# A change to a kernel

A Trainium2 kernel in Tile. Each change is traced through the code before it is run; then its result is given, and at the end why.

## The inputs

From the reference program:

~~~python
D_MODEL = 1024
BATCH = 1
SEQ = 256
DEPTH = 2
GRID_W = 64
CTX_LEN = 256
D_MIX = D_MODEL
HEAD_DIM = 64
POOL_GROUPS = 4
POOL_WINDOWS = (2, 4, 8, 16)
POOL_DIM = D_MIX // 4
POOL_GROUP_DIM = POOL_DIM // POOL_GROUPS
NA_HEADS = (D_MIX - POOL_DIM) // 2 // HEAD_DIM
NA_DIM = NA_HEADS * HEAD_DIM
NA_KH = 8
NA_KW = 16
RET_HEADS = (D_MIX - POOL_DIM - NA_DIM) // HEAD_DIM
RET_DIM = RET_HEADS * HEAD_DIM
RET_CHUNK = 128
D_FF = 2816
CONV_W = 3
ROPE_BASE = 10000.0
ROT_QUARTER = HEAD_DIM // 4
EPS = 1e-6
NEG_INF = -1e30
IN_SIZES = (POOL_DIM, NA_DIM, NA_DIM, NA_DIM, RET_DIM, RET_DIM, RET_DIM, RET_DIM)
IN_DIM = sum(IN_SIZES)
SPLIT_POINTS = tuple(int(s) for s in np.cumsum(IN_SIZES)[:-1])
GROUP_WIDTH = D_MODEL // 2
GROUP_HEADS = GROUP_WIDTH // HEAD_DIM
RW_HEADS = GROUP_HEADS
RW_DIM = GROUP_WIDTH
DECAY_LORA = 64
AAA_LORA = 64
GATE_LORA = 128
RW_GN_EPS = 64e-5
MLA_HEADS = GROUP_HEADS
MLA_NOPE = HEAD_DIM
MLA_ROPE = HEAD_DIM // 2
MLA_V = HEAD_DIM
TOP_K = 2
def setup_inputs(seed=0):
    out = dict(first_inputs(seed))
    for name, value in second_inputs(seed + 1).items():
        if name != "x":
            out[name + "_2"] = value
    return out
def setup_inputs(seed=0):
    import zlib
    import numpy as np
    out = dict(_drawn_inputs(seed))
    spreads = {}
    factors = {'na_rpb': 5.777, 'ret_gn_g': 3.933, 'mla_qnorm_0_2': 3.989, 'rw_lnx_b_0_2': 2.743}
    for name, (base, spread) in spreads.items():
        noise = np.random.default_rng([zlib.crc32(name.encode()), seed]).standard_normal(out[name].shape)
        drawn = base * np.exp(spread * noise) if base else spread * noise
        out[name] = __import__('jax').numpy.asarray(drawn.astype(out[name].dtype))
    for name, factor in factors.items():
        out[name] = (out[name] * factor).astype(out[name].dtype)
    return out
~~~

## The kernel

This version passes the check below. Parts that the changes do not touch are left out, as marked.

~~~python
from contextlib import ExitStack
import numpy as np
import concourse.bass as bass
import concourse.tile as tile
from concourse import mybir
from concourse._compat import with_exitstack
F32 = mybir.dt.float32
F32R = mybir.dt.float32r
AF = mybir.ActivationFunctionType
OP = mybir.AluOpType
AX = mybir.AxisListType
PSUM = bass.MemoryType.PSUM
P = 128
D = 1024
KT = 8
S = 256
DFF = 2816
NF = DFF // P
NEG = -1e30
MLA_STEPS = 1.4
MODS_FIRST = (0, 2, 3), (1, 4, 5)
# ... lines 22 to 28 stand in the diff
    ("norm2_g", 16), ("conv_w", 264), ("conv_b", 88), ("final_g", 8),
    ("norm_mix_0_2", 8), ("shift_mu_0_2", 14), ("rw_w0_0_2", 4), ("rw_a0_0_2", 4), ("rw_kk_0_2", 4),
    ("rw_ka_0_2", 4), ("rw_rk_0_2", 4), ("rw_lnx_g_0_2", 4), ("rw_lnx_b_0_2", 4), ("mla_qnorm_0_2", 2),
    ("mla_kvnorm_0_2", 1), ("norm_ffn_0_2", 8), ("norm_mix_1_2", 8), ("norm_ffn_1_2", 8), ("final_norm_2", 8),
)
VOFF = {}
_o = 0
for _n, _c in VECS:
    VOFF[_n] = _o
    _o += _c
NVEC = _o
def _const_parts():
# ... lines 41 to 44 left out
    out["mean"] = np.full((P, P), 1.0 / D, f)
# ... lines 46 to 121 left out
GROUPS = {
    "com": ("ident", "mean", "blk", "msel"),
# ... lines 124 to 130 left out
class Rwkv:
    def __init__(self, b, r, k, v, wa, gd, w2a2, g2):
        self.b, self.nc, self.mp = b, b.nc, b.mp
# ... lines 134 to 138 left out
    def padded(self, dst, src, g, ts):
        for par in range(2):
            rows = slice(64 * par, 64 * par + 64)
            self.nc.gpsimd.tensor_copy(dst[rows, par::2], src[rows, 2 * g:2 * g + 2, ts])
# ... lines 143 to 149 left out
    def decays(self):
# ... lines 151 to 154 left out
        for j in range(4):
# ... lines 156 to 158 left out
            nc.scalar.activation(sg[:, j], ps[:, :S], AF.Sigmoid, bias=b.v("rw_w0_0_2", j))
            nc.scalar.activation(a[:, j], ps[:, S:], AF.Sigmoid, bias=b.v("rw_a0_0_2", j))
# ... lines 161 to 164 left out
        nc.scalar.activation(flat(e0), flat(cum), AF.Exp, scale=-c0)
        nc.scalar.activation(flat(em), flat(cum), AF.Exp, scale=c0)
        nc.scalar.activation(flat(e1), flat(e1), AF.Exp, scale=-c0)
# ... lines 168 to 170 left out
    def removal(self):
        nc, b = self.nc, self.b
        TT = nc.vector.tensor_tensor
        k = self.k
        kn = self.kn = self.T4("kn")
        for j in range(4):
            nc.scalar.activation(kn[:, j], k[:, j], AF.Copy, scale=b.v("rw_kk_0_2", j))
        sq = self.T4("em")
        nc.scalar.activation(flat(sq), flat(kn), AF.Square)
        for j in range(0, 4, 2):
            nr = b.head_rstd(flat(sq[:, j:j + 2]), 512, None, 1e-12)
            TT(flat(kn[:, j:j + 2]), flat(kn[:, j:j + 2]), nr, op=OP.mult)
    def keys(self):
        nc, b = self.nc, self.b
        TT = nc.vector.tensor_tensor
# ... lines 186 to 188 left out
        for j in range(4):
            t = b.t2k()
            nc.scalar.activation(t[:, :S], a[:, j], AF.Identity, scale=b.v("rw_ka_0_2", j), bias=oka[:, j:j + 1])
            TT(k[:, j], k[:, j], t[:, :S], op=OP.mult)
        bb, kd = a, kn
        TT(flat(bb), flat(kn), flat(a), op=OP.mult)
        TT(flat(bb), flat(bb), flat(self.em), op=OP.mult)
        TT(flat(kd), flat(kn), flat(self.e1), op=OP.mult)
        self.bb, self.kd = bb, kd
    def blocks(self):
        nc, b, mp = self.nc, self.b, self.mp
# ... lines 200 to 207 left out
        for tt in range(2):
            ts = slice(tt * P, tt * P + P)
            for g in range(2):
# ... lines 211 to 213 left out
                t = b.t2k().rearrange("p (h t) -> p h t", h=4)
# ... lines 215 to 221 left out
    def mask(self, m):
        return self.b.c(m)[:, None, :].to_broadcast([P, 4, P])
    def inverses(self):
        nc, b, mp = self.nc, self.b, self.mp
        TT = nc.vector.tensor_tensor
# ... lines 227 to 231 left out
        for i in range(15):
            m = 15 - i
            t3 = tmp[:, :m * (i + 1)].rearrange("p (a b) -> p a b", b=i + 1)
            TT(t3, nt[:, i, i + 1:, None].to_broadcast([P, m, i + 1]),
               xx[:, 0, i:i + 1, :i + 1].to_broadcast([P, m, i + 1]), op=OP.mult)
# ... lines 237 to 243 left out
    def queries(self):
        nc, b = self.nc, self.b
        TT = nc.vector.tensor_tensor
        r, k, v = self.r, self.k, self.v
        kb, bon = self.em, self.cum
        TT(flat(bon), flat(r), flat(k), op=OP.mult)
        TT(flat(kb), flat(k), flat(self.em), op=OP.mult)
        TT(flat(r), flat(r), flat(self.e0), op=OP.mult)
        for j in range(4):
            nc.scalar.activation(bon[:, j], bon[:, j], AF.Copy, scale=b.v("rw_rk_0_2", j))
# ... lines 254 to 269 left out
    def group(self, g, yt):
        nc, b, mp = self.nc, self.b, self.mp
        TT = nc.vector.tensor_tensor
# ... lines 273 to 278 left out
        mb = b.c("mb16").rearrange("p (b j) -> p b j", b=8)[:, None].to_broadcast([P, 4, 8, 16])
# ... lines 280 to 282 left out
        for tt in range(2):
# ... lines 284 to 303 left out
            for m, dst in ((0, x), (1, xt)):
                nc.gpsimd.tensor_tensor(dst.rearrange("p h (b j) -> p h b j", b=8),
                                        self.xc[:, m, s0:s0 + 4, None, :].to_broadcast([P, 4, 8, 16]), mb, op=OP.mult)
# ... lines 307 to 327 left out
            nc.scalar.activation(tmt, each(lambda o, i: mm(o, ml[:, i], xt[:, i])), AF.Copy, scale=-1.0)
# ... lines 329 to 332 left out
            for par in range(2):
                rows = slice(64 * par, 64 * par + 64)
                nc.scalar.activation(wz[rows, par::2], ps[rows, :S].rearrange("p (j t) -> p j t", j=2), AF.Copy, scale=-1.0)
# ... lines 336 to 339 left out
            for c in range(2):
# ... lines 341 to 362 left out
                if ch < 3:
# ... lines 364 to 367 left out
                    TT(sg_, s3, self.el[:, 2 * g:2 * g + 2, ch:ch + 1].to_broadcast([P, 2, 64]), op=OP.mult)
# ... lines 369 to 382 left out
class Build:
    def __init__(self, ctx, tc, I, taps=None, upto=None):
        self.ctx, self.tc, self.nc, self.I = ctx, tc, tc.nc, I
# ... lines 386 to 390 left out
        self.cp = ctx.enter_context(tc.tile_pool(name="cp", bufs=1, reuse_waits="tile"))
# ... lines 392 to 394 left out
        self.eps = self.mk(self.cp, [P, 1], F32, "eps")
        nc.vector.memset(self.eps, 1e-6)
    def mk(self, pool, shape, dt=F32, tag=None, bufs=None):
        self.n += 1
        kw = {} if bufs is None else {"bufs": bufs}
        return pool.tile(shape, dt, name=f"{tag}_{self.n}", tag=tag, **kw)
    def psum(self, bufs):
        self.px = ExitStack()
        self.psb = bufs
        self.ps = self.px.enter_context(self.tc.tile_pool(name=f"ps{bufs[0]}", bufs=1, space=PSUM, reuse_waits="tile"))
    def mmps(self):
        return self.mk(self.ps, [P, 512], F32, "mm", self.psb[0])
    def smps(self):
        return self.mk(self.ps, [P, 512], F32, "sm", self.psb[1])
    def t2k(self):
        return self.mk(self.wk, [P, 512], F32, "t2k", self.nt2k)
    def c(self, name):
        return self.cs[name]
# ... lines 413 to 424 left out
    def v(self, name, i, n=1):
        o = VOFF[name]
        return self.V[:, o + i:o + i + n]
# ... lines 428 to 461 left out
    def fm(self, units, c0, act, t0, n, M=P):
        ah, al = act
        ps = self.mmps()
# ... lines 465 to 468 left out
    def side(self, ws, act, ns):
        ah, al = act
        ps = [self.mmps() for _ in ws]
# ... lines 472 to 477 left out
    def tm(self, units, c0, n, act, t0, M=P):
        ah, al = act
        ps = self.mmps()
# ... lines 481 to 484 left out
    def rstd(self, src, kts, n, ones, eps, lead=None):
        nc = self.nc
        nt = n // P
        lead = kts - 2 if lead is None else lead
        self.warm(3)
        ps = self.smps()
        r = self.mk(self.wk, [P, 8], F32, "rs", 1)
        total = self.mk(self.wk, [P, n], F32, "ssq", 1) if lead else None
        for k in range(kts):
            sq = self.t2k()
            nc.scalar.activation(sq[:, :n], src[:, k, :n], AF.Square)
            if k == (kts - 3 if lead else 1):
                nc.scalar.activation(r[:, 4:5], sq[:, :1], AF.Sqrt)
            if k < lead:
                if k:
                    nc.gpsimd.tensor_tensor(total, total, sq[:, :n], op=OP.add)
                else:
                    nc.gpsimd.tensor_copy(total, sq[:, :n])
                continue
            for i, x in enumerate((total, sq) if lead and k == lead else (sq,)):
                for t in range(nt):
                    nc.tensor.matmul(ps[:, t:t + 1], x[:, t * P:t * P + P], ones[:, :1],
                                     start=k == lead and i + t == 0, stop=k == kts - 1 and t == nt - 1)
        self.warm(2, sq[:, :P])
        nc.scalar.activation(r[:, :nt], ps[:, :nt], AF.Sqrt, bias=eps)
        nc.vector.reciprocal(r[:, :nt], r[:, :nt])
        out = self.smps()
        self.spread(out, r[:, :nt])
        self.warm(3, r[:, :nt])
        return out
    def warm(self, n, w=None):
        w = self.c("ident") if w is None else w
        ps = self.smps()
        for _ in range(n):
            self.nc.tensor.matmul(ps[:w.shape[1], :S], w, self.com[:, :S], start=True, stop=True)
    def head_rstd(self, sq, n, eps, floor=None):
# ... lines 521 to 523 left out
        for t in range(nt):
            nc.tensor.matmul(ps[:, 2 * t:2 * t + 2], sq[:, t * P:t * P + P], self.c("blk")[:, ::64],
                             start=True, stop=True)
        r = self.mk(self.wk, [P, 8], F32, "hr", 2)
        nc.scalar.activation(r[:, :2 * nt], ps[:, :2 * nt], AF.Sqrt, **({} if eps is None else {"bias": eps}))
        if floor is not None:
            nc.vector.tensor_scalar(r[:, :2 * nt], r[:, :2 * nt], floor, None, op0=OP.max)
        nc.vector.reciprocal(r[:, :2 * nt], r[:, :2 * nt])
        for t in range(nt):
            for hd in range(2):
                c = 2 * t + hd
                nc.tensor.matmul(out[64 * hd:64 * hd + 64, t * P:t * P + P], r[:, c:c + 1].to_broadcast([P, 64]),
                                 self.c("ident"), start=True, stop=True)
        return out
    def spread(self, out, cols):
        for t in range(cols.shape[1]):
            self.nc.tensor.matmul(out[:, t * P:t * P + P], cols[:, t:t + 1].to_broadcast([P, P]), self.c("ident"),
                                  start=True, stop=True)
    def first_rstd(self, h):
        nc = self.nc
        ps = self.smps()
        for k in range(KT):
            sq = self.t2k()
            nc.scalar.activation(sq, h[:, k], AF.Square)
            nc.tensor.matmul(ps, self.c("mean"), sq, start=k == 0, stop=k == KT - 1)
        self.warm(4)
        r = self.mk(self.wk, [P, 512], F32, "ssq", 1)
        nc.scalar.activation(r, ps, AF.Sqrt, bias=self.eps)
        nc.vector.reciprocal(r, r)
        return r
    def modnorm(self, h, act, streams, gs, sh, rs=None, first=None):
        nc = self.nc
        n = S * len(streams)
        rs = rs if rs is not None else self.rstd(h, KT, n, self.c("mean"), self.eps)
        ah, al = act
        for k in range(KT):
            xm = self.t2k()
            if first:
                first(k)
            for i, s in enumerate(streams):
                sl = slice(i * S, i * S + S)
                nc.vector.scalar_tensor_tensor(xm[:, sl], h[:, k, sl], gs[s][:, k:k + 1], rs[:, sl],
                                               op0=OP.mult, op1=OP.mult)
                if sh is None:
                    nc.scalar.copy(ah[:, k, sl], xm[:, sl])
                    nc.vector.tensor_tensor(al[:, k, sl], xm[:, sl], ah[:, k, sl].bitcast(F32), op=OP.subtract)
                else:
                    nc.scalar.activation(ah[:, k, sl], xm[:, sl], AF.Identity, bias=sh[s][:, k:k + 1])
                    nc.vector.scalar_tensor_tensor(al[:, k, sl], xm[:, sl], sh[s][:, k:k + 1],
                                                   ah[:, k, sl].bitcast(F32), op0=OP.add, op1=OP.subtract)
# ... lines 574 to 586 left out
    def mods(self, l, groups):
        nc = self.nc
        for grp in groups:
            m = self.m4[self.m4i % 2]
            self.m4i += 1
            for i, ch in enumerate(grp):
                ps = self.mmps()
# ... lines 594 to 610 left out
    def mods_v(self, l, chunks, ns):
        nc = self.nc
        for ch in chunks:
# ... lines 614 to 626 left out
            for s in range(ns):
                for j in range(3):
                    nc.tensor.matmul(ps[:, 3 * s + j:3 * s + j + 1], acc[s][:, j * P:j * P + P], self.c("mean")[:, :1],
# ... lines 630 to 656 left out
    def decay(self, l, h, cross):
# ... lines 658 to 660 left out
        e, t = self.t2k(), self.t2k()
        if cross:
            nc.scalar.activation(e, self.c("dist"), AF.Exp, scale=f, bias=self.lgb[:, 12 * l + h:12 * l + h + 1])
            nc.scalar.activation(t, self.c("dist"), AF.Exp, scale=self.lgn[:, 12 * l + 6 + h:12 * l + 7 + h],
                                 bias=self.lgb[:, 12 * l + 6 + h:12 * l + 7 + h])
# ... lines 666 to 675 left out
    def weights_t(self, scores, nkt):
# ... lines 677 to 679 left out
        for qt, sc in enumerate(scores):
            nm = self.mk(self.wk, [P, 1], F32, "nm", 4)
            nc.vector.tensor_reduce(nm, sc, axis=AX.X, op=OP.max, negate=True)
            pr = self.t2k()
            sm = self.mk(self.wk, [P, 1], F32, "sum", 4)
            nc.scalar.activation(pr[:, :n], sc, AF.Exp, bias=nm, accum_out=sm)
            nc.vector.reciprocal(sm, sm)
# ... lines 687 to 692 left out
    def pool_mix(self, l, p_t, out, ns):
        nc, I = self.nc, self.I
        ex = ExitStack()
        pp = ex.enter_context(self.tc.tile_pool(name=f"pool{l}", bufs=1, reuse_waits="tile"))
# ... lines 697 to 699 left out
        nc.gpsimd.tensor_copy(av[:, 0, 0, 0:1], self.late)
# ... lines 701 to 705 left out
        for gp in range(2):
# ... lines 707 to 714 left out
            m = self.t2k()
# ... lines 716 to 718 left out
            nc.scalar.activation(out[:, gp, :n], ps[:, :n], AF.Copy, scale=self.v("pool_scale", 2 * l + gp))
        ex.close()
    def rot(self, ps, dst, scale):
        nc = self.nc
        raw, t1 = self.t2k(), self.t2k()
        nc.scalar.activation(raw[:, :S], ps, AF.Copy, scale=scale)
# ... lines 725 to 728 left out
        nc.vector.tensor_tensor(dst, t1[:, :S], t1[:, S:], op=OP.add)
    def retention(self, l, hp, rq, rk, rv, gate, ns):
# ... lines 731 to 754 left out
        d = self.last(self.headnorm(ops, n, self.eps))
        nc.vector.tensor_scalar(d[:, :n], d[:, :n], self.v("ret_gn_g", 3 * l + hp), None, op0=OP.mult)
        nc.vector.tensor_tensor(gate, d[:, :n], gate, op=OP.mult)
    def headnorm(self, ops, n, eps, narrow=False):
        nc = self.nc
        y, d = self.t2k(), self.t2k()
        nc.scalar.activation(y[:, :n], ops[:, :n], AF.Copy, scale=1.0 / 64)
# ... lines 762 to 765 left out
        nc.scalar.activation(y[:, :n], d[:, :n], AF.Square, scale=0.125)
        if narrow:
            r = self.head_rstd(y, n, eps)
            yield
        else:
# ... lines 771 to 773 left out
            r = self.t2k()
            nc.scalar.activation(r[:, :n], ps[:, :n], AF.Sqrt, bias=eps)
            nc.vector.reciprocal(r[:, :n], r[:, :n])
        nc.vector.tensor_tensor(d[:, :n], d[:, :n], r[:, :n], op=OP.mult)
        return d
    def neighborhood(self, l, hp, naq, nak, nav, out, ns):
        nc, I = self.nc, self.I
        raw = self.mk(self.wk, [P, 2, 2, 4, 64], F32, "t4k", T4K)
        src = I["rpb"]
        if l == 0 and hp == 0:
            nc.gpsimd.tensor_copy(raw[:, :, 0, 0, 0], self.late.to_broadcast([P, 2]))
# ... lines 785 to 789 left out
        mb = self.c("nmask")[:, None, :].to_broadcast([P, 8, 64])
        ops = self.smps()
        heads = []
        for par in range(2):
            bm = self.t2k()
            nc.gpsimd.tensor_tensor(bm.rearrange("p (q i k) -> p q i k", q=2, i=4),
                                    raw[:, :, par, :, ::-1],
                                    self.c("nmask")[:, None, None, :].to_broadcast([P, 2, 4, 64]), op=OP.add)
# ... lines 798 to 816 left out
    def layer_a(self, l):
        nc, tc, I = self.nc, self.tc, self.I
        ns = 2 if l == 0 else 1
        N = 2 * S
        NX = ns * S
        ex = ExitStack()
        ap_ = ex.enter_context(tc.tile_pool(name=f"act{l}", bufs=1, reuse_waits="tile"))
        self.wk = ex.enter_context(tc.tile_pool(name=f"wk{l}", bufs=2, reuse_waits="tile"))
# ... lines 825 to 831 left out
        rs = self.first_rstd(h) if l == 0 else self.rstd(h, KT, N, self.c("mean"), self.eps)
        if l == 0:
# ... lines 834 to 838 left out
            self.weights(sx, "wpS", (7, 1), 1536, 768)
# ... lines 840 to 857 left out
        self.late = gs[0][:, 0:1]
        self.modnorm(h, act, (0, 1), gs, sh, rs)
        mx = ExitStack()
        mp = mx.enter_context(tc.tile_pool(name=f"mix{l}", bufs=1, reuse_waits="tile"))
        def tok(w, n, ntt, dst):
            w = self.load_w(w, KT, n)
            for tt in range(ntt):
                ps = self.tm(w, 0, n, act, tt * P)
                nc.scalar.copy(dst[:, tt], ps[:, :n])
# ... lines 867 to 876 left out
        first = dict(zip(lead, self.side(first, act, [{0: NX, 6: NX, 12: NX}.get(i, N) for i in lead])))
        pairs = [qk[:2], qk[2:]]
        def pool():
            with tc.tile_pool(name=f"p{l}", bufs=1, reuse_waits="tile") as pp:
# ... lines 881 to 883 left out
        def near(hp):
# ... lines 885 to 888 left out
            nc.scalar.activation(q[:, :NX], feat(hp, NX)[:, :NX], AF.Copy, scale=0.125)
# ... lines 890 to 894 left out
        def keep(hp):
# ... lines 896 to 903 left out
            nc.scalar.activation(rk[:, S:], ps[:, S:N], AF.Copy, scale=0.125)
# ... lines 905 to 929 left out
        self.modnorm(h, act, tuple(range(ns)), gs, sh)
        first = self.side(first, act, (NX,) * 3)
        fx = ExitStack()
        fp = fx.enter_context(tc.tile_pool(name=f"ffn{l}", bufs=1, reuse_waits="tile"))
# ... lines 934 to 941 left out
        for half in range(2):
# ... lines 943 to 951 left out
            for ft in range(0, KT, 2):
                ws = [self.load_w(I["w_down"][l, ft + i][:, half * HT:(half + 1) * HT], HT, P) for i in range(2)]
                ps = self.side(ws, (gh, gl), (NX, NX)) if ft == 0 else (self.fm(w, 0, (gh, gl), 0, NX) for w in ws)
# ... lines 955 to 960 left out
        rs = self.leave() if l else None
        ex.close()
        return rs
    def conv(self, l, ps, f, ns):
        nc = self.nc
        n = ns * S
        u = self.t2k()
        wv = lambda j: self.v("conv_w", (l * 3 + j) * 44 + f)
        nc.scalar.activation(u[:, :n], ps[:, :n], AF.Identity, bias=self.v("conv_b", l * 44 + f), scale=wv(1))
# ... lines 970 to 979 left out
    def weights(self, pool_ctx, name, bufs, slot=1536, sub=1536, side=None):
        self.slot, self.sub = slot, sub
        self.wp = pool_ctx.enter_context(self.tc.tile_pool(name=name, bufs=2, side=side, reuse_waits="tile"))
        self.wbufs = bufs
        self.extra = None
        self.nload = 0
    def raw(self):
        n = self.wbufs[0]
        if self.extra:
            self.nload += 1
            pool, m = self.extra
# ... lines 991 to 994 left out
        nc, I = self.nc, self.I
# ... lines 996 to 998 left out
    def block1(self):
        nc, I = self.nc, self.I
        bx = ExitStack()
        self.weights(bx, "wpA", (3,6),1536,768)
        self.bp = bx.enter_context(self.tc.tile_pool(name="bpA", bufs=1, reuse_waits="tile"))
# ... lines 1004 to 1013 left out
        nc.vector.tensor_scalar(self.lgb, self.lg, float(S), None, op0=OP.mult)
        self.mods_setup()
        rs = self.layer_a(0)
        if self.upto != "a0":
            rs, enter = self.layer_a(1)
            return rs, enter, bx
        bx.close()
    def leave(self):
        nc = self.nc
        self.warm(3)
        ps = self.smps()
        r = self.mk(self.wk, [P, 8], F32, "rs", 1)
        total = self.mk(self.wk, [P, 2 * S], F32, "ssq", 1)
        h = self.h
        for k in range(KT):
            sq = self.t2k()
            hk = self.h[:, k, :S]
            nc.scalar.activation(sq[:, :S], hk, AF.Square)
            nc.scalar.activation(sq[:, S:], hk, AF.Square, scale=self.v("final_g", k))
            if k == KT - 3:
                nc.scalar.activation(r[:, 4:5], sq[:, :1], AF.Sqrt)
            if k == 0:
                nc.gpsimd.tensor_copy(total, sq)
            elif k < KT - 2:
                nc.gpsimd.tensor_tensor(total, total, sq, op=OP.add)
            for x in {KT - 2: (total, sq), KT - 1: (sq,)}.get(k, ()):
                for t in range(4):
                    nc.tensor.matmul(ps[:, t:t + 1], x[:, t * P:t * P + P], self.c("mean")[:, :1],
                                     start=x is total and t == 0, stop=k == KT - 1 and t == 3)
        r1, r2 = r[:, :2], r[:, 2:4]
        self.warm(2, sq[:, :P])
        nc.scalar.activation(r1, ps[:, :2], AF.Sqrt, bias=self.eps)
        nc.vector.reciprocal(r1, r1)
        out = self.smps()
        self.spread(out, r1)
        self.warm(1, r1)
        nc.vector.tensor_tensor(r2, r1, r1, op=OP.mult)
        nc.vector.tensor_tensor(r2, r2, ps[:, 2:4], op=OP.mult)
        nc.scalar.activation(r2, r2, AF.Sqrt, bias=self.eps)
        nc.vector.reciprocal(r2, r2)
        self.spread(out[:, S:], r2)
        self.warm(5, r2)
        def enter(k):
            nc.vector.scalar_tensor_tensor(self.hb[:, k], h[:, k, :S], self.v("final_g", k), out[:, :S],
                                           op0=OP.mult, op1=OP.mult)
        return out[:, S:], enter
# ... lines 1060 to 1066 stand in the diff
        nc = self.nc
        ps = self.smps()
        nc.tensor.matmul(ps[:, :P], q[:, :P], k[:, :P], start=True, stop=True)
        nc.tensor.matmul(ps[:, P:P + S], q[:, P:], k, start=True, stop=True)
        yield
        sc = self.t2k()
        nc.vector.scalar_tensor_tensor(sc[:, :3 * P], ps[:, :3 * P], scale, self.c("causal"), op0=OP.mult, op1=OP.add)
        PT = self.t2k()
        pr = self.t2k()
        for qt, (c0, c1) in enumerate(((0, P), (P, 3 * P))):
            nm = self.mk(self.wk, [P, 1], F32, "nm", 4)
            nc.vector.tensor_reduce(nm, sc[:, c0:c1], axis=AX.X, op=OP.max, negate=True)
            sm = self.mk(self.wk, [P, 1], F32, "sum", 4)
            nc.scalar.activation(pr[:, c0:c1], sc[:, c0:c1], AF.Exp, bias=nm, accum_out=sm)
            nc.vector.reciprocal(sm, sm)
# ... lines 1082 to 1091 left out
    def layer_b0(self, rs=None, enter=None, leave=None):
        nc, tc, I = self.nc, self.tc, self.I
        ex = ExitStack()
        self.nt2k = 6
        self.weights(ex, "wpB0", (2, 4), 1536, 768, "right")
        ap_ = ex.enter_context(tc.tile_pool(name="actb0", bufs=1, side="right", reuse_waits="tile"))
        self.wk = ex.enter_context(tc.tile_pool(name="wkb0", bufs=2, side="right", reuse_waits="tile"))
# ... lines 1099 to 1103 left out
        self.modnorm(h, act, (0,), {0: self.v("norm_mix_0_2", 0, KT)}, None, rs, enter)
# ... lines 1105 to 1107 left out
        first = self.side(first, act, (S,) * 3)
        mp = self.mp = mx.enter_context(tc.tile_pool(name="mixb0", bufs=1, reuse_waits="tile"))
# ... lines 1110 to 1135 left out
        def shifted(ps, ft, dst):
            nc.scalar.activation(dst, ps, AF.Copy, scale=omu[:, ft:ft + 1])
            nc.vector.scalar_tensor_tensor(dst[:, 1:], ps[:, :S - 1], self.v("shift_mu_0_2", ft), dst[:, 1:],
# ... lines 1139 to 1165 left out
        t1 = self.t2k()
        ps = self.mmps()
        nc.tensor.matmul(ps[:, :S], self.c("rep"), kraw, start=True, stop=True)
        nc.tensor.matmul(ps[:, S:], self.c("rsw"), kraw, start=True, stop=True)
        nc.vector.tensor_tensor(t1[:, :S], ps[:, :S], self.c("cosM"), op=OP.mult)
        nc.vector.tensor_tensor(t1[:, S:], ps[:, S:], self.c("sinM"), op=OP.mult)
        nc.vector.tensor_tensor(kpe, t1[:, :S], t1[:, S:], op=OP.add)
        yt = mkact()
        mla = self.mla(wqn, wqr, wkv, ql, kvl, kpe, yt)
        self.rounds((rw.group(0, yt), 1), (mla, MLA_STEPS), (rw.group(1, yt), 1))
        self.tap("yt0", yt[0].bitcast(F32))
# ... lines 1177 to 1183 stand in the diff
        rs = self.rstd(h, KT, S, self.c("mean"), self.eps)
        ex.close()
        return rs
    def last(self, g):
        while True:
            try:
                next(g)
            except StopIteration as e:
                return e.value
    def rounds(self, *parts):
# ... lines 1194 to 1205 left out
            w = self.load_w(w_out[c // 2][:, k0:k0 + 4], 4, 2 * P)
            for ft in (c, c + 1):
                ps = self.fm(w, (ft - c) * P, yt, 0, S)
                self.nc.vector.tensor_tensor(self.h[:, ft, :S], ps[:, :S], self.h[:, ft, :S], op=OP.add)
                yield
    def ffn_b(self, act):
        nc, tc, I = self.nc, self.tc, self.I
        fx = ExitStack()
        fp = fx.enter_context(tc.tile_pool(name="ffnb", bufs=1, reuse_waits="tile"))
        gh = self.mk(fp, [P, NF, S], F32R, "gh")
# ... lines 1216 to 1222 stand in the diff
        for j in range(NF):
            ps = up(wg[j])
            a = self.t2k()
            nc.scalar.activation(a[:, :S], ps[:, :S], AF.Silu)
            ps = up(wu[j])
            nc.vector.tensor_tensor(a[:, :S], ps[:, :S], a[:, :S], op=OP.mult)
            self.split(gh[:, j], gl[:, j], a[:, :S])
        for ft in range(KT):
            ps = self.fm(self.load_w(I["ffn_wd_0_2"][ft], NF, P), 0, (gh, gl), 0, S)
            nc.vector.tensor_tensor(self.h[:, ft, :S], ps[:, :S], self.h[:, ft, :S], op=OP.add)
        fx.close()
    def rope(self, ps, swap, cos, sin, writes, scale=1.0):
        nc = self.nc
        raw, t1 = self.t2k(), self.t2k()
        nc.scalar.activation(raw[:, :S], ps, AF.Copy, scale=scale)
# ... lines 1238 to 1241 left out
        for dst, rows in writes:
            nc.vector.tensor_tensor(dst, t1[rows, :S], t1[rows, S:], op=OP.add)
    def mla(self, wqn, wqr, wkv, ql, kvl, kpe, yt):
        nc, mp, I = self.nc, self.mp, self.I
        vv = self.mk(mp, [P, 2, 8, 64], F32, "w2a2")
        def norm(x, kts, mult, name):
            ps = self.mmps()
            for i in range(kts):
                sq = self.t2k()
                nc.scalar.activation(sq[:, :S], x[:, i], AF.Square)
                for t in range(2):
                    nc.tensor.matmul(ps[:, t:t + 1], sq[:, t * P:t * P + P], self.c("mean")[:, :1],
                                     start=i + t == 0, stop=i == kts - 1 and t == 1)
            r = self.mk(self.wk, [P, 8], F32, "hr", 2)
            nc.scalar.activation(r[:, :2], ps[:, :2], AF.Sqrt, bias=self.eps, scale=mult)
            nc.vector.reciprocal(r[:, :2], r[:, :2])
            rs = self.mmps()
            self.spread(rs, r[:, :2])
            for i in range(kts):
                nc.vector.scalar_tensor_tensor(x[:, i], x[:, i], self.v(name, i), rs[:, :S], op0=OP.mult, op1=OP.mult)
        norm(ql, 2, 4.0, "mla_qnorm_0_2")
        norm(kvl, 1, 8.0, "mla_kvnorm_0_2")
        for tt in range(2):
            ps = self.mmps()
# ... lines 1266 to 1274 left out
        for g in range(2):
            ps = self.mmps()
# ... lines 1277 to 1283 left out
            for pair in ((0, 2), (1, 3)):
                ps = self.mmps()
# ... lines 1286 to 1294 left out
            for hp in range(2):
                ops = self.mmps()
# ... lines 1297 to 1305 left out
    def layer_b1(self, rs):
        nc, tc, I = self.nc, self.tc, self.I
        ex = ExitStack()
        ap_ = ex.enter_context(tc.tile_pool(name="actb1", bufs=1, reuse_waits="tile"))
        self.wk = ex.enter_context(tc.tile_pool(name="wkb1", bufs=2, reuse_waits="tile"))
# ... lines 1311 to 1315 left out
        self.modnorm(h, act, (0,), {0: self.v("norm_mix_1_2", 0, KT)}, None, rs)
        first = self.side(first, act, (S,) * 3)
        mp = ex.enter_context(tc.tile_pool(name="mixb1", bufs=1, reuse_waits="tile"))
        self.load_consts(mp, "B1")
        T8 = lambda tag: self.mk(mp, [P, 8, S], F32, tag)
        xp = ex.enter_context(tc.tile_pool(name="foxb1", bufs=1, side="right", reuse_waits="tile"))
# ... lines 1322 to 1338 left out
        on = self.mk(xp, [8, S], F32, "on")
        nc.vector.memset(on, 1.0)
        nc.vector.tensor_scalar(mn, ps[:8, :S], bf, 0.0, op0=OP.add, op1=OP.min)
        nc.scalar.activation(ab, ps[:8, :S], AF.Abs, bias=bf)
        nc.scalar.activation(ab, ab, AF.Exp, scale=-1.0)
        nc.scalar.activation(ab, ab, AF.Ln, bias=1.0)
# ... lines 1345 to 1347 left out
        nc.vector.tensor_tensor_scan(dc, on, mn, 0.0, op0=OP.mult, op1=OP.add)
# ... lines 1349 to 1358 left out
        live = []
# ... lines 1360 to 1367 left out
        def tok(i, dst):
            w = self.load_w(I["w_v_1_2"][i], KT, 512)
            for tt in range(2):
                nc.scalar.copy(dst[:, tt], self.tm(w, 0, 512, act, tt * P))
                step()
                step()
        def pair(kt, q, k, v, scale):
            ops = self.smps()
            heads = [self.attention(q(par), k(par), lambda i, c=64 * (2 * (kt % 4) + par): v[:, i, c:c + 64], 64 * par,
                                    ops[:, :S], scale) for par in range(2)]
# ... lines 1378 to 1383 left out
        for hp in range(4):
            ps = feat(hp)
            for par in range(2):
                nc.scalar.activation(fq[half(par), 2 * hp + par], ps[half(par)], AF.Copy, scale=0.125)
# ... lines 1388 to 1408 left out
        sums = [self.smps() for _ in range(4)]
        total = self.mk(ap_, [P, S], F32, "al")
        def routing(k):
            sq = self.t2k()
            nc.scalar.activation(sq[:, :S], h[:, k, :S], AF.Square)
            nc.vector.tensor_scalar(tg[:, k], h[:, k, :S], self.v("norm_ffn_1_2", k), None, op0=OP.mult)
            for tt in range(2):
                sl = slice(tt * P, tt * P + P)
                nc.tensor.matmul(sums[2 + tt][:, :8], tg[:, k, sl], rw[:, k], start=k == 0, stop=k == KT - 1)
            if k < KT - 2:
                if k == KT - 3:
                    nc.scalar.activation(root, sq[:, :1], AF.Sqrt)
                if k:
                    nc.gpsimd.tensor_tensor(total, total, sq[:, :S], op=OP.add)
                else:
                    nc.gpsimd.tensor_copy(total, sq[:, :S])
                return
            for src in (total, sq) if k == KT - 2 else (sq,):
                for tt in range(2):
                    nc.tensor.matmul(sums[tt][:, :1], src[:, tt * P:tt * P + P], self.c("mean")[:, :1],
# ... lines 1429 to 1434 left out
        for tt in range(2):
            for hf in range(2):
                ps = self.mmps()
                for k in range(4):
                    nc.tensor.transpose(ps[:, k * P:k * P + P], tg[:, 4 * hf + k, tt * P:tt * P + P], self.c("ident"))
                copies.append((tt, slice(512 * hf, 512 * hf + 512), ps))
        ex.close()
        return sums, copies
    def moe(self, sums, copies):
        nc, tc, I = self.nc, self.tc, self.I
        TT = nc.vector.tensor_tensor
        h = self.h
        ex = ExitStack()
        self.wk = ex.enter_context(tc.tile_pool(name="wkm", bufs=2, reuse_waits="tile"))
# ... lines 1449 to 1455 stand in the diff
        NC = FE // 512
        rx = ExitStack()
        rp = rx.enter_context(tc.tile_pool(name="rt", bufs=1, reuse_waits="tile"))
        th = self.mk(mp, [P, 2, D], F32R, "th")
        tl = self.mk(mp, [P, 2, D], F32R, "tl")
        sel = self.mk(mp, [P, 2, E], F32, "sel")
        pos = self.mk(mp, [P, 2, E], F32, "pos")
        comb = self.mk(mp, [P, 2, E, 2], F32R, "comb")
        idr = self.mk(mp, [P, P], F32R, "idr")
        nc.vector.tensor_copy(idr, self.c("ident"))
        rs = self.mk(rp, [P, 2], F32, "rst")
        lg = self.mk(rp, [P, 2, E], F32, "lgt")
        for tt in range(2):
            nc.scalar.activation(rs[:, tt:tt + 1], sums[tt][:, :1], AF.Sqrt, bias=self.eps)
        lr = self.mk(rp, [P, 2, E], F32, "lgr")
        for tt in range(2):
            nc.vector.tensor_copy(lr[:, tt], sums[2 + tt][:, :E])
        nc.vector.reciprocal(rs, rs)
        self.warm(3, rs)
        for tt, sl, ps in copies:
            nc.scalar.activation(th[:, tt, sl], ps, AF.Copy, scale=rs[:, tt:tt + 1])
        view = lambda t: t[:, :2 * E * E].rearrange("p (t a b) -> p t a b", t=2, a=E)
        gt, eq = view(self.t2k()), view(self.t2k())
        rk = self.mk(rp, [P, 2, E], F32, "rnk")
        a = lr[:, :, None, :].to_broadcast([P, 2, E, E])
        b = lr[:, :, :, None].to_broadcast([P, 2, E, E])
        TT(eq, a, b, op=OP.is_equal)
        TT(eq, eq, self.c("elow").rearrange("p (a b) -> p a b", a=E)[:, None].to_broadcast([P, 2, E, E]), op=OP.mult)
        TT(gt, a, b, op=OP.is_gt)
        TT(gt, gt, eq, op=OP.add)
# ... lines 1486 to 1494 left out
        G = self.mk(mp, [P, 2, E, SLOTS], F32R, "G")
        def dispatch(e):
            for tt in range(2):
                nc.vector.tensor_scalar(G[:, tt, e], self.c("iota")[:, :SLOTS], pos[:, tt, e:e + 1], sel[:, tt, e:e + 1],
# ... lines 1499 to 1501 left out
        for tt, sl, pt in copies:
            nc.vector.scalar_tensor_tensor(tl[:, tt, sl], pt, rs[:, tt:tt + 1], th[:, tt, sl].bitcast(F32),
                                           op0=OP.mult, op1=OP.subtract)
        self.warm(3, sel[:, 0])
# ... lines 1506 to 1511 left out
        def gates():
            for tt in range(2):
                nc.vector.tensor_scalar(lg[:, tt], lr[:, tt], rs[:, tt:tt + 1], None, op0=OP.mult)
# ... lines 1515 to 1518 left out
                nc.scalar.activation(ex_, lg[:, tt], AF.Exp, bias=nm)
                TT(ex_, ex_, sel[:, tt], op=OP.mult)
                nc.vector.tensor_reduce(sm, ex_, axis=AX.X, op=OP.add)
                nc.vector.reciprocal(sm, sm)
# ... lines 1523 to 1525 left out
        def gather(e0):
            xh = self.mk(mp, [P, KT, 2 * SLOTS], F32R, "xh")
            xl = self.mk(mp, [P, KT, 2 * SLOTS], F32R, "xl")
            for k in range(KT):
                ps = self.smps()
                for m, src in enumerate((th, tl)):
                    for tt in range(2):
                        nc.tensor.matmul(ps[:, m * S:m * S + 2 * SLOTS], src[:, tt, k * P:k * P + P], G[:, tt, e0:e0 + 2],
                                         start=tt == 0, stop=tt == 1)
                nc.scalar.copy(xh[:, k], ps[:, :2 * SLOTS])
                nc.vector.tensor_copy(xl[:, k], ps[:, S:S + 2 * SLOTS])
            return xh, xl
# ... lines 1538 to 1543 left out
        prev = None
        dn = None
        for e in range(E):
            for ch in range(NC):
                a = self.gate_up(mp, e, ch, x, (e % 2) * SLOTS)
                if e % 2 and ch == NC - 1 and e + 1 < E:
                    nx = gather(e + 1)
                if prev is not None:
                    dn = self.down(dn, *prev, NC)
                    if prev[1] == NC - 1:
                        self.combine(mp, prev[0], dn, G, comb, idr)
# ... lines 1555 to 1565 stand in the diff
    def gate_up(self, mp, e, ch, x, c0):
        nc, I = self.nc, self.I
        TT = nc.vector.tensor_tensor
        pg = [self.tm(self.load_w(I[n][e, ch], KT, 512), 0, 512, x, c0, SLOTS)[:SLOTS] for n in ("moe_wg_1_2", "moe_wu_1_2")]
        s = self.t2k()[:SLOTS]
        nc.scalar.activation(s, pg[0], AF.Silu)
        TT(s, s, pg[1], op=OP.mult)
        ps = self.smps()[:, :4 * SLOTS]
        for j in range(4):
            nc.tensor.transpose(ps[:, j * SLOTS:j * SLOTS + SLOTS], s[:, j * P:j * P + P], self.c("ident")[:SLOTS, :SLOTS])
        ah = self.mk(mp, [P, 4, SLOTS], F32R, "eah", 2)
        al = self.mk(mp, [P, 4, SLOTS], F32R, "eal", 2)
        p3 = ps.rearrange("p (j t) -> p j t", j=4)
        nc.scalar.copy(ah, p3)
        TT(al, p3, ah.bitcast(F32), op=OP.subtract)
        return ah, al
    def down(self, dn, e, ch, a, NC):
        if ch == 0:
            dn = [self.mk(self.ps, [P, 512], F32, "dn", 2)[:SLOTS] for _ in range(2)]
# ... lines 1585 to 1593 left out
    def combine(self, mp, e, dn, G, comb, idr):
        nc = self.nc
        TT = nc.vector.tensor_tensor
        gt, cs, yh, yl = self.returning(mp, e, G, comb, idr)
        for hf in range(2):
            sl = slice(512 * hf, 512 * hf + 512)
            nc.scalar.activation(yh[:, sl], dn[hf], AF.Copy, scale=cs)
# ... lines 1601 to 1609 left out
    def returning(self, mp, e, G, comb, idr):
        nc = self.nc
        gt = self.mk(mp, [P, S], F32R, "GT")[:SLOTS]
        ps = self.smps()[:SLOTS]
        for tt in range(2):
            nc.tensor.matmul(ps[:, tt * P:tt * P + P], G[:, tt, e], idr, start=True, stop=True)
        nc.scalar.copy(gt, ps[:, :S])
        ps = self.smps()[:SLOTS]
        for tt in range(2):
            nc.tensor.matmul(ps[:, :2], G[:, tt, e], comb[:, tt, e], start=tt == 0, stop=tt == 1)
        cs = self.mk(self.wk, [P, 1], F32, "cse", 2)[:SLOTS]
        nc.vector.tensor_reduce(cs, ps[:, :2], axis=AX.X, op=OP.add)
        yh = self.mk(mp, [P, D], F32R, "yh")[:SLOTS]
        yl = self.mk(mp, [P, D], F32R, "yl")[:SLOTS]
        return gt, cs, yh, yl
    def end(self, mp, dn, e, ch, a, NC, G, comb, idr, of, out):
        nc = self.nc
        TT = nc.vector.tensor_tensor
        h = self.h
        gt, cs, yh, yl = self.returning(mp, e, G, comb, idr)
        r = self.mk(self.wk, [P, S], F32, "t2k", self.nt2k)
        nc.scalar.activation(r[:, :1], a[0][:, 0, :1].bitcast(F32), AF.Identity, scale=0.0, bias=1.0)
        nc.scalar.activation(r[:, :1], r[:, :1], AF.Sqrt)
        units = [[(k0 + i, wh[:, i], wl[:, i])
# ... lines 1634 to 1640 stand in the diff
            nc.vector.scalar_tensor_tensor(yl[:, sl], ps, cs, yh[:, sl].bitcast(F32), op0=OP.mult, op1=OP.subtract)
        hv = lambda q: h[:, 2 * q:2 * q + 2].rearrange("p a b -> p (a b)")
        sq = {}
        def back(q):
            ps = self.mmps()
            for i in range(2):
                f = slice((2 * q + i) * P, (2 * q + i) * P + P)
                nc.tensor.matmul(ps[:, i * S:i * S + S], yh[:, f], gt, start=True, stop=False)
# ... lines 1649 to 1659 stand in the diff
        down(0, slice(0, 4))
        evict(0)
        evict(1)
        down(1, slice(0, 3))
        back(0)
        down(1, slice(3, 4))
        back(1)
        square(0)
        square(1)
        evict(2)
        evict(3)
        add(0)
# ... lines 1672 to 1690 stand in the diff
        nr = -(-(S - SLOTS) // P)
        rec = self.mk(self.dp, [P, 2, 8, nr + 2], F32, "rec")
        rs = self.mk(mp, [P, 2, 8, nr + 2], F32, "recs")
        nc.vector.tensor_copy(rs[:, :, :, 0], sel)
        TT(rs[:, :, :, 1], comb[:, :, :, 0].bitcast(F32), comb[:, :, :, 1].bitcast(F32), op=OP.add)
        for i in range(nr):
            nc.vector.tensor_scalar(rs[:, :, :, 2 + i], pos, float(-SLOTS - i * P), None, op0=OP.add)
        nc.sync.dma_start(out=rec, in_=rs)
        n = nc.values_load(cnti[0:1, 0:1], min_val=0, max_val=S)
        with tc.If(n > SLOTS):
            with tc.For_i(0, 8, 1) as e:
                r = self.mk(mp, [P, 2, nr + 2], F32, "ovr")
                nc.sync.dma_start(out=r, in_=rec[:, :, bass.ds(e, 1), :].rearrange("p t o c -> p t (o c)"))
                for rnd in range(nr):
                    G = self.mk(mp, [P, 2, P], F32, "eah", 2)
# ... lines 1706 to 1712 stand in the diff
                        for src in (th, tl):
                            for tt in range(2):
                                nc.tensor.matmul(ps[:, :P], src[:, tt, k * P:k * P + P].bitcast(F32), G[:, tt],
                                                 start=i == 0, stop=i == 3)
                                i += 1
                        nc.scalar.copy(xg[:, k], ps[:, :P])
                    dn = [self.mk(self.ps, [P, 512], F32, "dn", 2) for _ in range(2)]
                    def wload(src, kn, cols):
                        t = self.mk(self.wp, [P, self.slot], F32, "wf", self.wbufs[0])
                        t3 = t[:, :kn * cols].rearrange("p (k c) -> p k c", k=kn)
                        nc.sync.dma_start(out=t3, in_=src)
                        return t3
                    for ch in range(7):
                        pg = []
                        for name in ("moe_wg_1_2", "moe_wu_1_2"):
                            ps = self.mmps()
                            for k0 in range(0, KT, 4):
                                w = wload(I[name][bass.ds(e, 1), ch, :, k0:k0 + 4, :].rearrange("o p k c -> p (o k) c"), 4, 512)
                                for i in range(4):
                                    nc.tensor.matmul(ps, xg[:, k0 + i], w[:, i], start=k0 + i == 0, stop=k0 + i == KT - 1)
                            pg.append(ps)
                        s = self.t2k()
# ... lines 1735 to 1739 left out
                        at = self.t2k()
# ... lines 1741 to 1750 left out
                    for tt in range(2):
                        nc.tensor.matmul(ps[:, tt * P:tt * P + P], G[:, tt], self.c("ident"), start=True, stop=True)
                    nc.scalar.copy(gt, ps[:, :S])
                    ps = self.smps()
                    for tt in range(2):
                        nc.tensor.matmul(ps[:, :1], G[:, tt], r[:, tt, 1:2], start=tt == 0, stop=tt == 1)
# ... lines 1757 to 1759 left out
                    for hf in range(2):
                        nc.scalar.activation(y[:, 512 * hf:512 * hf + 512], dn[hf], AF.Copy, scale=cse)
# ... lines 1762 to 1766 left out
    def block2(self, *entry):
        self.dp = self.ctx.enter_context(self.tc.tile_pool(name="dp", bufs=1, space=bass.MemoryType.DRAM))
        rs = self.layer_b0(*entry)
# ... lines 1770 to 1772 left out
        self.load_consts(self.ctx.enter_context(self.tc.tile_pool(name="cm", bufs=1, reuse_waits="tile")), "M")
        routed = self.layer_b1(rs)
# ... lines 1775 to 1794 left out
def host(inputs):
# ... lines 1796 to 1818 left out
    a["ctxT"] = feature_major(inputs["ctx"][0])
# ... lines 1820 to 1828 left out
def tile_two_blocks(ctx: ExitStack, tc: tile.TileContext, I: dict):
    Build(ctx, tc, I).run()
# ... lines 1831 to 1835 left out
    I = {n: nc.dram_tensor(n, a.shape, mybir.dt.from_np(a.dtype), kind="ExternalInput").ap() for n, a in arrays.items()}
# ... lines 1837 to 1841 left out
~~~

## The check

Each version is built for the chip and then run in the instruction-level simulator with its race detector on. The run must end, and the outputs must be finite and agree with the reference within bounds. A version can fail by a data race, a semaphore race, a deadlock, NaN or inf, wrong values, a read of memory that it has not written, or a refusal by the build. The simulator fills memory that was never written with NaN and refuses most reads of bytes that still belong to an earlier tile. Tile gives a tile its slot at its first write; tiles of one tag take their slots in the order in which the code first writes them, while other ready work may be reordered; a deadlock over slots is found when the kernel is built. The race detector takes semaphore waits and drains, with what follows from them, as order. Queue order serves between TensorE's matmuls and transposes, except in the row-tile case below; on another engine it does not order a compute instruction's write after an earlier compute instruction's read, whatever the distance. It also counts as data races, when nothing orders them, two engines on one PSUM bank and 32-partition quadrant, reads included; two matmuls from different row tiles of one tiling mode into one bank and quadrant; and two Pool instructions in which different Q7 cores both read or both write the same 16 partitions, the cores being counted from each operand's start partition. A wait on an engine's compute instruction covers its earlier compute instructions. Most reads of SBUF or PSUM bytes last written under another tensor's name are refused, padding included.

## Change 1, to the kernel above

~~~diff
--- before.py
+++ after.py
@@ -22,7 +22,7 @@
 B0_ORDER = (3, 4, 5, 6, 7, 12, "removal", 0, "decays", 13, 2, 8, 17, "keys", 10, 11, "blocks", 1, 9, 14, "inverses", 15, 16, "queries")
 A_ORDER = (("r0", "p", "n0", "r1", "n1", "n2", "r2"), ("n0", "n1", "r0", "r1", "n2", "r2", "p"))
 T4K = 4
-SLOTS = 128
+SLOTS = 96
 B0_AHEAD = {"removal": 30, "decays": 60}
 VECS = (
     ("c", 8), ("c_ctx", 8), ("b_mod", 96), ("norm1_g", 16), ("pool_scale", 4), ("ret_gn_g", 6),
@@ -1060,7 +1060,7 @@
     def norm_into(self, dst, name, then=lambda k: None):
         rs = self.rstd(self.h, KT, S, self.c("mean"), self.eps, 0)
         for k in range(KT):
-            self.nc.vector.scalar_tensor_tensor(dst[:, k, :S], self.h[:, k, :S], self.v(name, k), rs[:, :S],
+            self.nc.vector.scalar_tensor_tensor(dst[k // 4][:, k % 4, :S], self.h[:, k, :S], self.v(name, k), rs[:, :S],
                                                 op0=OP.mult, op1=OP.mult)
             then(k)
     def attention(self, q, k, v, opart, ops, scale):
@@ -1177,7 +1177,7 @@
         mx.close()
         self.last(self.out_proj(I["w_out_0_2"], yt, 0))
         self.tap("hm0", h)
-        self.weights(self.ctx, "wpM", (6, 4), 2048, 1024)
+        self.weights(self.ctx, "wpM", (5, 5), 2048, 1024)
         act = mkact()
         self.ffn_b(act)
         self.tap("hf0", h)
@@ -1216,7 +1216,8 @@
         gl = self.mk(fp, [P, NF, S], F32R, "gl")
         wg, wu = I["ffn_wg_0_2"], I["ffn_wu_0_2"]
         first = [self.load_w(w, KT, P) for w in (wg[0], wu[0], wg[1])]
-        self.modnorm(self.h, act, (0,), {0: self.v("norm_ffn_0_2", 0, KT)}, None)
+        rs = self.rstd(self.h, KT, S, self.c("mean"), self.eps, 4)
+        self.modnorm(self.h, act, (0,), {0: self.v("norm_ffn_0_2", 0, KT)}, None, rs)
         first = self.side(first, act, (S,) * 3)
         def up(w):
             return first.pop(0) if first else self.fm(self.load_w(w, KT, P), 0, act, 0, S)
@@ -1449,7 +1450,7 @@
         mp = ex.enter_context(tc.tile_pool(name="moe", bufs=1, reuse_waits="tile"))
         self.nt2k = 3
         self.t2k()
-        self.extra = (ex.enter_context(tc.tile_pool(name="wx", bufs=1, side="right", reuse_waits="tile")), 6)
+        self.extra = (ex.enter_context(tc.tile_pool(name="wx", bufs=1, side="right", reuse_waits="tile")), 7)
         self.nload = self.wbufs[0]
         E = 8
         FE = 3584
@@ -1555,11 +1556,11 @@
                 prev = (e, ch, a)
             if e % 2:
                 x = nx
-        of = self.mk(mp, [P, KT, S], F32, "xh")
+        of = [self.mk(mp, [P, 4, S], F32, t) for t in ("xh", "xl")]
         out = I["out"].rearrange("(k p) t -> p k t", p=P)
         self.end(mp, dn, *prev, NC, G, comb, idr, of, out)
         def finish():
-            self.norm_into(of, "final_norm_2", lambda k: k % 2 and nc.sync.dma_start(out=out[:, k - 1:k + 1], in_=of[:, k - 1:k + 1]))
+            self.norm_into(of, "final_norm_2", lambda k: k % 2 and nc.sync.dma_start(out=out[:, k - 1:k + 1], in_=of[k // 4][:, k % 4 - 1:k % 4 + 1]))
         self.overflow(mp, cnti, pos, sel, comb, th, tl, finish)
         ex.close()
         self.px.close()
@@ -1634,7 +1635,7 @@
                   for k0, kn, wh, wl in self.load_w(self.I["moe_wd_1_2"][e, ch][:, :, 512 * hf:512 * hf + 512], 4, 512)
                   for i in range(kn)] for hf in range(2)]
         sums = self.smps()
-        xl = self.mk(mp, [P, 2, 2 * S], F32, "xl")
+        late = self.mk(mp, [P, 2, 2 * S], F32, "G")
         def evict(q):
             sl, ps = slice(S * q, S * q + S), dn[q // 2][:, S * (q % 2):S * (q % 2) + S]
             nc.scalar.activation(yh[:, sl], ps, AF.Copy, scale=cs)
@@ -1649,11 +1650,13 @@
                 nc.tensor.matmul(ps[:, i * S:i * S + S], yl[:, f], gt, start=False, stop=True)
             TT(hv(q), hv(q), ps, op=OP.add)
         def square(q):
-            sq[q] = self.t2k() if q < 2 else xl[:, q - 2]
+            sq[q] = self.t2k() if q < 2 else late[:, q - 2]
             nc.scalar.activation(sq[q], hv(q), AF.Square)
         def add(q):
             for i in range(2):
-                nc.tensor.matmul(sums[:, :S], self.c("mean"), sq[q][:, i * S:i * S + S], start=q + i == 0, stop=q + i == 4)
+                for t in range(2):
+                    nc.tensor.matmul(sums[:, t:t + 1], sq[q][:, i * S + t * P:i * S + t * P + P], self.c("mean")[:, :1],
+                                     start=q + i + t == 0, stop=q + i + t == 5)
         def down(hf, ks):
             for k, wh, wl in units[hf][ks]:
                 self.mm3(dn[hf], a[0][:, k], a[1][:, k], wh, wl, False, k == 3)
@@ -1672,19 +1675,21 @@
         back(2)
         back(3)
         add(1)
+        self.warm(1)
         for k in range(4):
-            nc.scalar.activation(of[:, k], h[:, k], AF.Copy, scale=self.v("final_norm_2", k))
+            nc.scalar.activation(of[k // 4][:, k % 4], h[:, k], AF.Copy, scale=self.v("final_norm_2", k))
         for q in (2, 3):
             square(q)
             add(q)
         for k in range(4, KT):
-            nc.vector.tensor_scalar(of[:, k], h[:, k], self.v("final_norm_2", k), None, op0=OP.mult)
-        nc.scalar.activation(r, sums[:, :S], AF.Sqrt, bias=self.eps)
-        nc.vector.reciprocal(r, r)
-        for q in (3, 0, 1, 2):
-            eng = nc.gpsimd if q == 3 else nc.vector
-            eng.tensor_tensor(of[:, 2 * q:2 * q + 2], of[:, 2 * q:2 * q + 2], r[:, None, :].to_broadcast([P, 2, S]), op=OP.mult)
-            nc.sync.dma_start(out=out[:, 2 * q:2 * q + 2], in_=of[:, 2 * q:2 * q + 2])
+            nc.vector.tensor_scalar(of[k // 4][:, k % 4], h[:, k], self.v("final_norm_2", k), None, op0=OP.mult)
+        nc.scalar.activation(r[:, :2], sums[:, :2], AF.Sqrt, bias=self.eps)
+        nc.vector.reciprocal(r[:, :2], r[:, :2])
+        rs = self.mmps()
+        self.spread(rs, r[:, :2])
+        for q in range(4):
+            TT(of[q // 2][:, 2 * (q % 2):2 * (q % 2) + 2], of[q // 2][:, 2 * (q % 2):2 * (q % 2) + 2], rs[:, None, :S].to_broadcast([P, 2, S]), op=OP.mult)
+            nc.sync.dma_start(out=out[:, 2 * q:2 * q + 2], in_=of[q // 2][:, 2 * (q % 2):2 * (q % 2) + 2])
     def overflow(self, mp, cnti, pos, sel, comb, th, tl, finish):
         nc, tc, I = self.nc, self.tc, self.I
         TT = nc.vector.tensor_tensor
@@ -1706,7 +1711,7 @@
                     for tt in range(2):
                         nc.vector.tensor_scalar(G[:, tt], self.c("iota"), r[:, tt, 2 + rnd:3 + rnd], r[:, tt, 0:1],
                                                 op0=OP.is_equal, op1=OP.mult)
-                    xg = self.mk(mp, [P, KT, P], F32, "xl")
+                    xg = self.mk(mp, [P, KT, P], F32, "G")
                     for k in range(KT):
                         ps = self.smps()
                         i = 0
~~~

### Trace

Step 1. Inventory, in the diff's order.
- `SLOTS` 128 → 96: shapes of `G`, `xh`, `xl`, `eah`, `eal`, the M of gate/up/down, and the overflow threshold and `nr`.
- `norm_into`: the destination becomes a pair of 4-k tiles.
- `wpM` (6, 4) → (5, 5).
- `ffn_b`: explicit `rstd` with lead 4.
- `wx` 6 → 7 buffers.
- `of`: two [P,4,S] tiles on tags `xh` and `xl`; DMA slices follow.
- `end`: the late squares move from tag `xl` to tag `G`.
- `add`: sums by token into columns 0 and 1 of `sums`.
- Tail: `warm(1)`, two-column root, `spread` into an `mmps` bank, all four multiplies on Vector.
- `overflow`: `xg` moves from `xl` to `G`.

Step 2. Do the 96-wide shapes agree? `G` is [P,2,8,96], so `G[:, tt, e0:e0+2]` has 192 columns. Gather writes `ps[:, m*S:m*S+192]`: 0..191 and 256..447, inside 512. `xh` is [P,8,192]. `gate_up` takes `c0` 0 or 96 and M=96. The four transposes read `s[:96, j*128..]` with a 96×96 identity and fill columns 0..383, and `p3` is [P,4,96], matching `eah`. `dn` is sliced to 96 rows, as are `yh`, `yl`, `gt` and `cs`, so `back` contracts over 96 written rows. No row 96..127 of them is read in the printed lines. All of these start at partition 0, so no second row tile arises.

Step 3. Tokens ranked 96 and above. `dispatch` compares `iota[:, :96]` with `pos`, and the rest must go through overflow. `nr = ceil(160/128) = 2`. `rs[..., 2+i]` holds pos−96 and pos−224; iota 0..127 covers ranks 96..223, then 224..255. The record has 4 columns, `ovr` is [P,2,4], and `r[:, tt, 2+rnd:3+rnd]` reaches column 3. The guard `n > SLOTS` follows the constant. Coverage is complete, whether or not the drawn routing takes the branch. The calculation of `cnti` is not printed.

Step 4. `of` across overflow. `finish` writes both `of` tiles inside the branch, so `xh` and `xl` stay held there. An `xg` left on `xl` would wait for a tile released only later; the diff moves it with `xg = self.mk(mp, [P, KT, P], F32, "G")`. Who holds `G` then? `late`, whose last readers are the `add` matmuls before overflow. The local selection tile named `G` has tag `eah`. Per round, `xg` is written, read by the expert's matmuls and then released, so round two can take the slot. Unprinted tiles of the branch are not judged.

Step 5. Can `late` take `G` while the dispatch matrix is wanted? Its first write is `square(2)`. The last reads of the matrix are in `returning(mp, e, G, comb, idr)`, called at the top of `end`, and in earlier `combine` calls. All precede it in the code, and the slot's release waits for the accessors. Size is 4096 B in a 6144 B slot. Likewise `of[0]` and `of[1]` are first written after the last `gate_up` has read `x`.

Step 6. `add` by hand. Trip q=0,i=0,t=0 has start, which clears the bank's bits and writes column 0. Trip t=1 finds column 1's bit clear and overwrites. All later trips accumulate, such as q=2,i=1,t=0 reading `late[:, 0, 256:384]`. The last, q=3,i=1,t=1, gives 5, hence stop. No second start falls on `sums`, and the disjoint columns match the Trainium skill's PSUM page on groups sharing a bank. The operand is squares [features, tokens] against a 1/1024 column, so the result is a mean per token on partitions.

Step 7. The tail. `r[:, :2]` is written by Sqrt from `sums[:, :2]`, then inverted. `spread` makes `out[m, n] = cols[n]` for columns 0..127 and 128..255, all before the read of `rs[:, None, :S]`. That multiply has one PSUM input and one SBUF input on Vector, which is legal. Pool no longer takes part, as it must not with a PSUM operand. Slices: q=3 gives `of[1][:, 2:4]` and `out[:, 6:8]`. In `finish`, k=5 gives `of[1][:, 0:2]` and `out[:, 4:6]`, also right.

Step 8. Slots of `t2k`: `nt2k` is 3; `r`, `sq[0]` and `sq[1]` fill it. `square(2)` and `square(3)` use `late`, so no fourth is wanted. `warm(1)` takes an `smps` bank, and to run while `sums` is live it needs at least two `sm` slots. The bank counts for `moe` are left out, so that part is unproved, but there is no printed evidence of one slot.

Step 9. `rstd` with lead 4. k=0 copies to `total` and 1..3 add. At k=4 the loop takes `(total, sq)` with start at i+t=0. k=5 does the dummy root into `r[:, 4:5]`, and 5..7 go straight to matmuls, with stop at k=7,t=1. Each k counts once. `modnorm` receives the same kind of PSUM tile as before, and the call order is unchanged.

Step 10. Weight pools. If a `sub` slot is an hi/lo pair of 4096 B each, (6,4) is 49152+32768 = 81920 B and (5,5) is 40960+40960 = 81920 B. `end` holds 2 halves × 2 pieces of 2048/1024, which is 4 of 5 pairs. `ffn_b` holds 3. The extra pool and the ring give 5+7 = 12, as 6+6 did. The rotation lines in `raw` are left out.

Step 11. Space in `moe`. The extra raw buffer adds 8192 B. Savings: `G` 8192→6144, `xh` 8192→6144 and `xl` 8192→6144 give 6144 B; `eah` and `eal`, two buffers each, 2048→1536, give 2048 B. Sum 8192 B, an exact offset. `recs` grows 192→256 B; `ovr` goes from 24 to 32 B, nothing or 8 B depending on padding. Net growth is about 64 B. The full total cannot be formed from the printed lines, so a refusal remains a small chance.

Step 12. Weighing. No certain fault was found. The riskiest new access is `late` over tag `G`, closed by `returning` standing before `square(2)`; next is `of[1]` on `xl`, closed by moving `xg` to `G`. What remains is unseen bank counts and a few bytes of space. The forecast is that the version passes.

Verdict before the run: it passes the check (chance of passing: 81 in 100).

### Result

The version passed the check.

## Why change 1 passed

A near version deadlocked:

~~~text
DeadlockException: Deadlock detected!
Tile xl_5193_25312 (needed by I-25295, BassTileLoopBlock from kernel.py::1706) is waiting for a slot of tag 'xl' of pool 'moe' (bufs=1); all of that tag's slots are held by xl_5161_25134.
If the tiles on a line above must be live at the same time, raise bufs= for their tag or give some of them another tag.
  line 1843, in kernel: with tile.TileContext(nc) as tc:
~~~

From that version to this one:

~~~diff
--- before.py
+++ after.py
@@ -1712,5 +1712,5 @@
                         nc.vector.tensor_scalar(G[:, tt], self.c("iota"), r[:, tt, 2 + rnd:3 + rnd], r[:, tt, 0:1],
                                                 op0=OP.is_equal, op1=OP.mult)
-                    xg = self.mk(mp, [P, KT, P], F32, "xl")
+                    xg = self.mk(mp, [P, KT, P], F32, "G")
                     for k in range(KT):
                         ps = self.smps()
~~~

The easiest place to break is the slot of tag `xl` across `overflow`. The change puts half the output there, `of = [self.mk(mp, [P, 4, S], F32, t) for t in ("xh", "xl")]`. `end` writes it, and `finish`, passed to `overflow`, writes it again and stores it. Its release must therefore follow those accesses. Pool `moe` has one slot for this tag; the pool is made with `bufs=1`, and only a tag such as `eah` asks for two.

The near version left `xg` on `xl`. Its message says `xl_5193_25312`, needed by the loop block, waits for the only slot, held by `xl_5161_25134`. These are likely `xg` and `of[1]`: the loop waits for a tile that the later `finish` still uses. The rule, from the message, is that a tile needed in the loop cannot take a slot whose holder is still live.

The only differing line is now `xg = self.mk(mp, [P, KT, P], F32, "G")`. The former holders of `G` are done by then: the dispatch matrix is last read in `returning`, before `square(2)`, and `late` is last read by `add(3)`, before `overflow`. The loop's own `G` carries tag `eah`. In the kernel before the change, `of` was one tile on `xh`, and the `xl` squares were finished before `overflow`, so `xg` could use `xl`.

On a chip. No chip run of this version is shown, and a pass in the simulator leaves that open.

The trace in hindsight. The forecast was right. Step 4 decided it: it said an `xg` left on `xl` "would wait for a tile released only later", which is the near version's deadlock, and it checked who holds `G`. Step 5 closed the matching risk for `late`. Recounted: the space offset is 6144 + 2048 = 8192 B, `nr` is 2, and the last `add` sum is 5. Step 3's `cnti`, step 4's remaining branch tiles, step 8's bank counts and step 10's pair layout rest on left-out lines, as does step 11's total. The pass settles that the build found space and slots. Whether the drawn routing enters the overflow branch is not shown by the run.

To carry over. When a change moves a tile that stays live past a loop or conditional onto another tag, check every tile first written inside that block under the same tag, and check that the tag it moves to has no holder still in use.
